# A change to a kernel

A Trainium2 kernel in raw Bass. Each change is traced through the code before it is run; then its result is given, and at the end why.

## The inputs

From the reference program:

~~~python
D_MODEL = 1024
BATCH = 1
SEQ = 256
DEPTH = 2
DEC_BATCH = 8
DEC_SEQ = 4
PAST_LEN = 256
PAGE_SIZE = 128
SSD_EXPAND = 2
D_INNER = SSD_EXPAND * D_MODEL
SSD_HEAD_DIM = 64
SSD_HEADS = D_INNER // SSD_HEAD_DIM
SSD_GROUPS = 8
SSD_HPG = SSD_HEADS // SSD_GROUPS
D_STATE = 128
CONV_WIDTH = 4
CONV_DIM = D_INNER + 2 * SSD_GROUPS * D_STATE
SSD_CHUNK = 128
ATTN_HEAD_DIM = 64
HEADS_PER_GROUP = 4
WINDOWS = (128, 512, 2048)
DILATIONS = (1, 4, 16)
N_DIL_GROUPS = 3
ATTN_HEADS = N_DIL_GROUPS * HEADS_PER_GROUP
ATTN_WIDTH = ATTN_HEADS * ATTN_HEAD_DIM
ATTN_OUT_WIDTH = HEADS_PER_GROUP * ATTN_HEAD_DIM
ATTN_BLOCK = 128
ATTN_SCALE = ATTN_HEAD_DIM ** -0.5
REL_BUCKETS = 32
REL_MAX_DIST = 2048
D_FF = 2816
FFN_RES = 0.5
NORM_EPS = 1e-6
IN_SIZES = (D_INNER, CONV_DIM, SSD_HEADS, ATTN_WIDTH, ATTN_WIDTH, ATTN_WIDTH, D_MODEL, D_MODEL)
IN_WIDTH = D_INNER + CONV_DIM + SSD_HEADS + 3 * ATTN_WIDTH + 2 * D_MODEL
kernel_name = 'hybrid_ssd_dilated_attn_decoder'
~~~

The reference program's inputs, by name, type and shape:

~~~text
x_prompt: float32 [1, 256, 1024]
x_sample: float32 [8, 4, 1024]
cache_kv_w128: float32 [2, 8, 128, 2, 4, 64]
cache_kv_w512: float32 [2, 8, 256, 2, 4, 64]
cache_kv_w2048: float32 [2, 8, 256, 2, 4, 64]
state_conv: float32 [2, 8, 3, 4096]
state_ssm: float32 [2, 8, 32, 64, 128]
rel_bias: float32 [32, 12]
ffn1_norm: float32 [2, 1024]
ffn1_w13: float32 [2, 1024, 5632]
ffn1_w2: float32 [2, 2816, 1024]
mix_norm: float32 [2, 1024]
w_in: float32 [2, 1024, 10528]
conv_w: float32 [2, 4, 4096]
conv_b: float32 [2, 4096]
dt_bias: float32 [2, 32]
a_log: float32 [2, 32]
d_skip: float32 [2, 32]
ssd_norm: float32 [2, 2048]
w_ssd_out: float32 [2, 2048, 1024]
w_attn_out: float32 [2, 256, 1024]
w_o: float32 [2, 1024, 1024]
ffn2_norm: float32 [2, 1024]
ffn2_w13: float32 [2, 1024, 5632]
ffn2_w2: float32 [2, 2816, 1024]
final_norm: float32 [1024]
~~~

## The kernel

This version passes the check below. Parts that the changes do not touch are left out, as marked.

~~~python
from contextlib import ExitStack
import numpy as np
import concourse.bass as bass
from concourse import mybir
F32 = mybir.dt.float32
F32R = mybir.dt.float32r
ALU = mybir.AluOpType
ACT = mybir.ActivationFunctionType
AX = mybir.AxisListType
P = 128
D = 1024
KD = D // P
TP = 256
NB, NT = 8, 4
TS = NB * NT
T = TP + TS
FF = 2816
KF = FF // P
DI = 2048
KI = DI // P
CONV = 4096
KC = CONV // P
CW = 4
HEADS = 32
HD = 64
NS = 128
G = 8
HPG = 4
# ... lines 29 to 32 left out
SCALE = HD ** -0.5
# ... lines 34 to 40 left out
PADDED = CW - 1 + TP + NB * (CW - 1 + NT)
SEQ0 = CW - 1 + TP
RUN = CW - 1 + NT
CONVED = PADDED - (CW - 1)
PITCH = 320
# ... lines 46 to 50 left out
CS_W = TP + TS + NB
# ... lines 52 to 55 left out
OFF_W = RUN * NT
# ... lines 57 to 80 left out
XBC_UNITS = 2 * PAIRS_XBC
assert XBC_START + sum(XBC_KEYS + XBC_SOFTMAX + XBC_PROMPT) + XBC_VALUES == KC
XBC_AHEAD = (KC - sum(XBC_PROMPT)) // 2 - 1
SIDE_TILES = 3 * G
def side_unit(n):
    return (True, n // 3) if n % 3 == 1 else (False, n - (n + 1) // 3)
def constants():
    f = np.float32
    i = np.arange(P)
    sq = np.zeros((P, 4, P), f)
    sq[:, 0] = np.eye(P)
    sq[:, 1] = 1
    sq[:, 2] = i[:, None] <= i[None]
    sq[:, 3] = i[:, None] > i[None]
    j = np.arange(TS)
    same = j[:, None] // NT == j[None] // NT
    small = np.zeros((TS, 6 * TS + NB), f)
# ... lines 98 to 104 stand in the diff
    line = np.zeros((32, NG, W_LINE), f)
    line_mask = np.full((HPG, NG, W_LINE), MASKED, f)
    d = 255 - np.arange(W_LINE)
    for g, dil in enumerate(DIL):
        ok = (d >= 0) & (d % dil == 0) & (d // dil <= REACH)
        line[bucket(np.maximum(d, 0))[ok], g, np.nonzero(ok)[0]] = 1
        line_mask[:, g, ok] = 0
    hot = np.zeros((P, OLD + NEW), f)
    mask = np.full((P, OLD + NEW), MASKED, f)
    row_q, row_b = i % NT, i // (HPG * NT)
    def key(col, q, dist):
        hot[32 * q + bucket(np.array(dist)), col] = 1
    col = 0
    for g, dil in enumerate(DIL):
        for n in range(KEYS[g]):
            at = n if g < 2 else 16 * (n // NT) + n % NT
            for q in range(NT):
# ... lines 122 to 126 left out
    for g, dil in enumerate(DIL):
        for n in range(TS):
            for q in range(NT):
                dist = q - n % NT
                if dist >= 0 and dist % dil == 0:
                    key(col, q, dist)
                    mask[(row_q == q) & (row_b == n // NT), col] = 0
            col += 1
    delta = np.zeros((P, P), f)
    delta[:] = (i[:, None] // 32) == (i[None] % NT)
    return {"c_square": sq, "c_small": small, "c_pick": pick, "c_line": line, "c_line_mask": line_mask,
            "c_hot": hot, "c_mask": mask, "c_delta": delta}
class Signal:
    def __init__(self, sem, per, credit=0):
        self.sem, self.per, self.credit = sem, per, credit
    def at(self, layer, n):
        return layer * self.per + (n + self.credit)
def trunk(nc, x_prompt, x_sample, cache_kv_w128, cache_kv_w512, cache_kv_w2048, state_conv, state_ssm,
# ... lines 145 to 150 left out
    assert DEPTH == 2
# ... lines 152 to 160 left out
    def place(name, shape, dt=F32, at=None):
        size = 4 * int(np.prod(shape[1:]))
        size += -size % 32
        if at is None:
            at = cursor[0]
            cursor[0] += size
        assert at + size <= 229344, (name, at + size)
        return nc.alloc_sbuf_tensor_at(name, shape, dt, offset=at)
# ... lines 169 to 178 left out
    ao_hi = place("attn_hi", [P, 2, T], F32R)
    ao_lo = place("attn_lo", [P, 2, T], F32R)
    attn_at = cursor[0]
    attn = place("attn", [P, 2, T])
    silu_z = place("silu_z", [P, 2, T], at=attn_at)
    bias_p = place("bias_prompt", [P, NG * HPG, 2 * P])
# ... lines 185 to 191 stand in the diff
    sgt_4 = small[:, 2 * TS + NB:]
    vec_a = place("vec_a", [P, P])
    vec_b = place("vec_b", [80, P])
    conv_wt = place("conv_wt", [P, CW * KC])
    vecs = place("vecs", [P, 80])
    V_CONVB, V_F1, V_MIX, V_F2, V_SSD, V_FIN = 0, 32, 40, 48, 56, 72
    rows3 = place("rows3", [P, 3, HEADS])
    a_head = place("a_head", [P, HEADS])
    skip = place("skip", [P, KI])
    eps = place("eps", [P, 1])
    warm = place("warm", [P, 1])
    q_diag = place("q_diag", [P, 2 * NG, NB, 2 * NT])
    dt_fm = place("dt_fm", [HEADS, TP + P], at=attn_at)
# ... lines 205 to 212 left out
    flat = place("flat", [P, KC, PITCH])
    h_hi = place("h_hi", [P, KF, T], F32R, at=F_AT)
    gates = flat[:, KI:2 * KI, 0:T]
    R1 = cursor[0]
    cursor[0] += 39168
    h_lo = place("h_lo", [P, KF, T], F32R, at=R1)
    qkv = place("qkv", [P, 18, T], at=R1)
    conv_in = place("conv_in", [NB * (CW - 1), CONV], at=R1 + 20736)
    kv_p = place("kv_p", [P, 2, NG, 2, 256], at=R1 + 20736)
    kv_s = place("kv_s", [TS, NG, 2, 256], at=R1 + 20736 + 12288)
    conv_out = place("conv_out", [27, CONV], at=R1)
    y_hi = place("y_hi", [P, KI, T], F32R, at=R1)
    y_lo = place("y_lo", [P, KI, T], F32R, at=R1 + 4 * KI * T)
    R2 = cursor[0]
    class Plan:
        def __init__(self, at):
            self.now = at
        def __call__(self, name, shape, dt=F32):
            size = 4 * int(np.prod(shape[1:]))
            size += -size % 32
            at, self.now = self.now, self.now + size
            return place(name, shape, dt, at=at)
    r = Plan(R2)
    x_in = r("x_in", [P, 2, D])
    xs_in = r("xs_in", [TS, D])
    rf = Plan(R1 + 4 * KF * T)
    lines = rf("lines", [HPG, NG, W_LINE])
    line_mask = rf("line_mask", [HPG, NG, W_LINE])
    rf = Plan(F_AT + 4 * KF * T)
# ... lines 242 to 244 left out
    delta = rf("delta", [P, NB, HPG, NT])
    rel4 = rf("rel4", [P, NG * HPG])
    rel_q = rf("rel_q", [P, NG, NB, HPG, NT])
    r = Plan(R2)
# ... lines 249 to 257 left out
    r = Plan(R2)
    kv_in = [r(f"kv_in{n}", [P, 4, 256]) for n in range(KV_BUFS)]
    sc_s = place("sc_s", [P, OLD + NEW], at=r.now)
# ... lines 261 to 264 left out
    r = Plan(R2 + 16384 + 2176)
    p_wide = r("p_wide", [P, 4, NB, 2 * HPG * NT])
    assert r.now <= R2 + 16384 + 2 * 3584
    o_rows = place("o_rows", [P, 256], at=R2 + 16384)
    r = Plan(R2)
# ... lines 270 to 272 left out
    acc = place("acc", [P, 2, PADDED], at=R1 + 4 * 12 * T)
    tails = place("tails", [P, KC, 9, CW - 1], at=R1 + 16384)
    assert 4 * KC * 27 + 16384 <= 4 * 18 * T
    r = Plan(R2)
    h0 = [r(f"h0_{n}", [P, NB, NS]) for n in range(3)]
    h0_t = r("h0_t", [P, NB, P])
    sums = r("sums", [P, HPG, 2, P])
# ... lines 280 to 293 stand in the diff
    off_t = r("off_t", [P, 2, P])
    h_end = r("h_end", [P, 2, NS])
    xdt_s = r("xdt_s", [P, 256])
    xdte_s = r("xdte_s", [P, 256])
    b_diag = r("b_diag", [P, 2, NS])
    cbm_s = r("cbm_s", [TS, TS])
# ... lines 300 to 305 stand in the diff
    print_free = 229344 - cursor[0]
    assert print_free > 24000
    ps = nc.alloc_psum_tensor("ps", [P, 8, 512], F32)
    with ExitStack() as ctx:
        def sem(name, per, credit=0):
            return Signal(ctx.enter_context(nc.semaphore(name)), per, credit)
# ... lines 312 to 364 left out
        kv_out = sem("kv_out", 16 * 6)
# ... lines 366 to 391 left out
        xbc_first = sem("xbc_first", XBC_UNITS)
        xbc_taken = sem("xbc_taken", KC)
        conv_ready = sem("conv_ready", XBC_UNITS)
        xbc_ready = sem("xbc_ready", XBC_UNITS)
        tails_ready = sem("tails_ready", XBC_UNITS)
        tails_turned = sem("tails_turned", 8)
        tails_copied = sem("tails_copied", 8)
        conv_done_out = sem("conv_done_out", 32)
        ssd_turned = sem("ssd_turned", G)
        b_ready = sem("b_ready", G)
        sums_in = sem("sums_in", 64 * G)
        seg_ready = sem("seg_ready", G)
        four_ready = sem("four_ready", G)
        b_turned = sem("b_turned", G)
        dec_ready = sem("dec_ready", G)
        e_ready = sem("e_ready", G)
        xdt_ready = sem("xdt_ready", G)
        m_ready = sem("m_ready", G)
        h_mid_product = sem("h_mid_product", G)
        h_mid_ready = sem("h_mid_ready", G)
        y_product = sem("y_product", G)
        y_read = sem("y_read", G)
        h_end_ready = sem("h_end_ready", G)
        h_end_out = sem("h_end_out", 16 * G)
        h0_in = [sem(f"h0_in{n}", 16) for n in range(3)]
# ... lines 417 to 423 stand in the diff
        h_new_out = [sem(f"h_new_out{n}", 16 * len(range(n, KI, 3))) for n in range(3)]
        side_first = sem("side_first", SIDE_TILES // 2)
        side_taken = sem("side_taken", SIDE_TILES)
        silu_z_ready = sem("silu_z_ready", G)
        z_used = sem("z_used", G)
# ... lines 429 to 442 left out
        TILE_B, TILE_C = KI, KI + G
# ... lines 444 to 446 left out
        def wait(eng, signal, layer, n):
            eng.wait_ge(signal.sem, signal.at(layer, n))
# ... lines 449 to 451 left out
        def _(sp):
# ... lines 453 to 470 left out
            sp.dma_start(pick[:], c_pick).then_inc(const_in.sem, 16)
# ... lines 472 to 493 left out
            with sp.Fori(0, DEPTH) as l:
                sp.wait_ge(rows_used.sem, l + 1)
                settle(sp)
                for n, v in enumerate((dt_bias, a_log, d_skip)):
                    sp.dma_start(rows3[:, n, :], v[bass.ds(l, 1)].broadcast_to((P, HEADS)))\
# ... lines 499 to 516 left out
                def cache(n):
# ... lines 518 to 530 left out
                    sp.dma_start(buf[0:64, 3, :], cache_kv_w2048[bass.ds(l, 1), b, :, kv]
                                 .rearrange("a (m r) h e -> (a m) r (h e)", r=16)[:, 0:NT])\
# ... lines 533 to 562 left out
                def decay_sums(g):
# ... lines 564 to 575 left out
                    for j in range(2):
                        sp.dma_start(e_sums[g % 2][64 * j:64 * j + 64],
                                     decay_dram[heads, P:].rearrange("(t j) c -> j t c", j=2)[j:j + 1]
                                     .broadcast_to((64, 2, E_W))).then_inc(sums_in.sem, 16)
                def side(n):
                    gate, j = side_unit(n)
                    unit(n % 2, m + (M_SIDE + n // 2), raw[n % 2][:].rearrange("p (k n) -> p k n", k=KD),
                         columns(w_in, l, (C_G if gate else C_Z) + 256 * j))
                def states(t):
                    settle(sp)
                    src = state_ssm[bass.ds(l, 1), :, 2 * t:2 * t + 2].rearrange("a b h p n -> (a h p) b n")
                    sp.dma_start(h0[t % 3][:], src).then_inc(h0_in[t % 3].sem, 16)
# ... lines 588 to 591 left out
                wait(sp, xbc_ready, l, XBC_UNITS)
# ... lines 593 to 630 left out
        def _(act):
# ... lines 632 to 634 left out
            def high_unit(s, m):
                act.wait_ge(raw_in[s].sem, m * 16 + 16)
                act.wait_ge(unit_done[s].sem, m + 1)
                act.activation(w_hi[s][:], raw[s][:], ACT.Copy).then_inc(hi_ready[s].sem, 1)
            def norm(l, n, ready, m):
# ... lines 640 to 648 left out
                for part in range(4):
                    tiles = slice(2 * part, 2 * part + 2)
                    wait(act, normed_part, l, part + 1)
                    act.activation(u_hi[:, tiles], full[:, tiles], ACT.Copy).then_inc(u_hi_ready.sem, 1)
            def high_half(s, m):
                act.wait_ge(raw_in[s].sem, m * 16 + 16)
                act.wait_ge(unit_done[s].sem, m + 1)
                act.activation(w_hi[s][:, 0:D], raw[s][:, 0:D], ACT.Copy).then_inc(hi_ready[s].sem, 1)
# ... lines 657 to 672 left out
            def swiglu(l, m0, n0):
# ... lines 674 to 686 left out
                act.activation(w_hi[0][:, D:], raw[0][:, D:], ACT.Copy).then_inc(early_hi.sem, 1)
# ... lines 688 to 691 left out
                act.activation(w_hi[0][:, 0:D], raw[0][:, 0:D], ACT.Copy).then_inc(hi_ready[0].sem, 1)
# ... lines 693 to 701 left out
            with act.Fori(0, DEPTH) as l:
# ... lines 703 to 717 left out
                act.activation(qkv[:, 0:2, :], ps[:, 2:4, 0:T], ACT.Copy).then_inc(evac[1].sem, 1)
                with act.Fori(1, PAIRS_QKV) as i:
                    for s in range(2):
                        high_unit(s, m + (M_QKV + 1 + i))
                        act.wait_ge(unit_done[s].sem, m + (M_QKV + 2 + i))
                        act.activation(qkv[:, bass.ds(i * 4 + (2 * s - 2), 2), :], ps[:, 2 * s:2 * s + 2, 0:T],
                                       ACT.Copy).then_inc(evac[s].sem, 1)
                def xbc_silu(n):
                    wait(act, conv_ready, l, n + 1)
                    tiles = slice(2 * n, 2 * n + 2)
                    act.activation(flat[:, tiles, 0:TP], acc[:, :, 0:TP], ACT.Silu)
                    act.activation(flat[:, tiles, TP:T].rearrange("p t (b c) -> p t b c", c=NT),
                                   acc[:, :, SEQ0:PADDED].rearrange("p t (b c) -> p t b c", c=RUN)
                                   [:, :, :, 0:NT], ACT.Silu).then_inc(xbc_ready.sem, 1)
                def xbc(q):
# ... lines 733 to 737 left out
                    act.activation(flat[:, q, SEQ0:PADDED].rearrange("p (b c) -> p b c", c=RUN)[:, :, CW - 1:],
                                   ps[:, bank, TP:T].rearrange("p (b c) -> p b c", c=NT), ACT.Copy)
                    act.activation(flat[:, q, CW - 1:SEQ0], ps[:, bank, 0:TP], ACT.Copy).then_inc(xbc_taken.sem, 1)
# ... lines 741 to 746 left out
                act.activation(dt_w[0][:], dt_w[1][:], ACT.Exp)
                act.activation(a_head[:], rows3[:, 1, :], ACT.Exp).then_inc(dt_exp_ready.sem, 1)
# ... lines 749 to 752 left out
                act.activation(sums_fm[:], ps[0:HEADS, 7, 0:CS_W], ACT.Copy).then_inc(sums_ready.sem, 1)
                act.activation(sums_tm[:, 0:2, :], ps[:, 4, 256:320].rearrange("p (c h) -> p c h", c=2), ACT.Copy)
                act.activation(sums_tm[0:TS, 2, :], ps[0:TS, 4, 320:352], ACT.Copy)
                act.activation(to_end[:], ps[:, 4, 128:256].rearrange("p (c h) -> p c h", c=4), ACT.Exp)\
# ... lines 757 to 759 left out
                def key_tiles(b):
                    wait(act, k_turned, l, b + 1)
                    act.activation(k_t[b % 2][:, 0, :], ps[:, 4 + 2 * (b % 2), 0:OLD], ACT.Copy)
                    act.activation(k_t[b % 2][:, 1, :], ps[:, 5 + 2 * (b % 2), 0:OLD], ACT.Copy)\
# ... lines 764 to 771 left out
                act.activation(st[:, 0:3, :], ps[:, 0, 0:3 * P].rearrange("p (k c) -> p k c", k=3), ACT.Copy)
                act.activation(st[0:64, 3, :], ps[0:64, 0, 3 * P:4 * P], ACT.Copy)
                act.activation(st_new[:], ps[0:TS, 1, 0:3 * P].rearrange("p (k c) -> p k c", k=3), ACT.Copy)\
# ... lines 775 to 778 left out
                act.activation(sc_s[:], sc_s[:], ACT.Exp, bias=stat_s[0][:], accum_out=stat_s[1][:])\
# ... lines 780 to 783 left out
                for n in range(2):
                    own, rows_b = slice(16 * n, 16 * n + 16), slice(4 * n, 4 * n + 4)
                    act.activation(p_wide[:, 0:3, rows_b, own],
                                   ps[:, 4, 0:3 * P].rearrange("p (k b c) -> p k b c", k=3, b=NB)[:, :, rows_b], ACT.Copy)
                    act.activation(p_wide[0:64, 3, rows_b, own],
                                   ps[0:64, 4, 3 * P:4 * P].rearrange("p (b c) -> p b c", b=NB)[:, rows_b], ACT.Copy)
                    last = act.activation(st_new[:].rearrange("p g (b n c) -> p g b n c", b=4, n=2)[:, :, :, n],
                                          ps[0:TS, 5, 0:3 * P].rearrange("p (g n b c) -> p g n b c", g=NG, n=2, b=4)
                                          [:, :, n], ACT.Copy)
# ... lines 793 to 795 left out
                def exponentials(n):
                    k = n % 2 + 1
                    wait(act, max_p_ready, l, n + 1)
                    act.activation(sc_p[n % 2][:, :, 0:k * P], sc_p[n % 2][:, :, 0:k * P], ACT.Exp,
# ... lines 800 to 802 left out
                for n in range(2 * HPG):
# ... lines 804 to 806 left out
                    act.activation(pt_p[n % 2][:, :, 0:k, :].rearrange("p g k c -> p k g c"), src[:, 0:k],
                                   ACT.Copy).then_inc(pt_p_ready.sem, 1)
# ... lines 809 to 812 left out
                xbc_silu(XBC_UNITS - 1)
                act.drain()
                for n in range(8):
                    wait(act, tails_turned, l, n + 1)
                    act.activation(conv_out[:, n * 512:(n + 1) * 512], ps[0:27, n, :], ACT.Copy)\
                        .then_inc(tails_copied.sem, 1)
                def side(q):
                    n, half = q // 2, q % 2
                    gate, j = side_unit(n)
                    if half:
                        act.wait_ge(unit_done[n % 2].sem, m + (M_SIDE + n // 2 + 2))
                    else:
                        wait(act, side_first, l, n + 1)
                    if not gate and not half and j:
                        wait(act, z_used, l, j)
                    dst = gates[:, 2 * j + half, :] if gate else silu_z[:, half, :]
                    act.activation(dst, ps[:, SIDE_BANK, 0:T], ACT.Copy).then_inc(side_taken.sem, 1)
                    if half and not gate:
                        act.drain()
                        act.activation(silu_z[:], silu_z[:], ACT.Silu).then_inc(silu_z_ready.sem, 1)
                def side_high(q):
                    high_unit(q // 2 % 2, m + (M_SIDE + q // 4 + 1))
# ... lines 835 to 849 stand in the diff
                    for c in range(2):
                        act.activation(b_tm[:, c, :], ps[:, 7, c * P:(c + 1) * P], ACT.Copy)
# ... lines 852 to 862 stand in the diff
                    if g:
# ... lines 864 to 878 stand in the diff
                    if n == 1:
                        for j in range(3):
                            wait(act, h_new_out[j], l, h_new_out[j].per)
                    act.activation(y_sq[:, 4 * n:4 * n + 4, :], flat[:, 4 * n:4 * n + 4, 0:T], ACT.Square)\
                        .then_inc(y_sq_ready.sem, 1)
# ... lines 884 to 906 left out
            for c in range(2):
                last = act.activation(y_out[:, c, :].rearrange("p (k c) -> p k c", k=2),
                                      ps[:, 2 * c:2 * c + 2, :], ACT.Copy)
            last.then_inc(end_copied.sem, 1)
        @block.vector
        def _(dve):
# ... lines 913 to 974 left out
            def swiglu(l, m0, n0, vectors=False):
                rinv_2 = rinv[:].unsqueeze(1).broadcast_to((P, 2, T))
# ... lines 977 to 1040 left out
            with dve.Fori(0, DEPTH) as l:
# ... lines 1042 to 1085 left out
                for half in range(2):
                    h = slice(64 * half, 64 * half + 64)
                    last = dve.tensor_copy(q_diag[h, :, :, NT * half:NT * half + NT],
                                           qkv[h, 0:6, TP:T].rearrange("p t (b q) -> p t b q", q=NT))
                last.then_inc(q_diag_ready.sem, 1)
                wait(dve, conv_state_turned, l, 1)
                dve.memset(flat[:, :, 0:CW - 1], 0.0)
                for t in range(0, KC, 16):
                    last = dve.tensor_copy(flat[:, t:t + 16, SEQ0:PADDED].rearrange("p t (b c) -> p t b c", c=RUN)
# ... lines 1095 to 1105 left out
                def xbc(n):
# ... lines 1107 to 1109 left out
                    dve.tensor_copy(tails[:, 2 * n:2 * n + 2], flat[:, 2 * n:2 * n + 2, TP:TP + 9 * RUN]
                                    .rearrange("p t (j c) -> p t j c", c=RUN)[:, :, :, 0:CW - 1])\
                        .then_inc(tails_ready.sem, 1)
                    if n:
                        wait(dve, xbc_ready, l, n)
                    for w in range(CW):
                        for t in range(2):
                            tile = 2 * n + t
                            src, dst = flat[:, tile, w:w + CONVED], acc[:, t, 0:CONVED]
# ... lines 1119 to 1181 left out
                for pair in range(2):
                    for half in range(2):
                        h = slice(64 * half, 64 * half + 64)
                        src = ps[h, 7, pair * P:(pair + 1) * P].rearrange("p (b n c) -> p n b c", b=4, n=2)
                        at = NT * (2 * pair + half)
                        last = dve.tensor_copy(attn[h, pair, TP:T].rearrange("p (n b q) -> p n b q", n=2, b=4),
                                               src[:, :, :, at:at + NT])
                last.then_inc(o_s_copied.sem, 1)
                for n in range(2 * HPG):
# ... lines 1191 to 1197 left out
                    if XBC_AHEAD + n < XBC_UNITS:
                        xbc(XBC_AHEAD + n)
                outputs(2 * HPG - 1)
                split(ao_hi[:], ao_lo[:], attn[:]).then_inc(attn_ready.sem, 1)
                wait(dve, to_end_ready, l, 1)
                wait(dve, kv_out, l, 16 * 6)
                def times_z(g):
                    wait(dve, silu_z_ready, l, g + 1)
# ... lines 1206 to 1226 stand in the diff
                def side_low(q):
                    low_unit(q // 2 % 2, m + (M_SIDE + q // 4 + 1))
                decays(0)
                for g in range(G):
                    heads = slice(HPG * g, HPG * g + HPG)
# ... lines 1232 to 1234 left out
                    for c in range(2):
                        dve.tensor_tensor(xdt[:, c, :].rearrange("p (h e) -> p h e", h=HPG),
                                          ps[:, c, 0:256].rearrange("p (h e) -> p h e", h=HPG),
                                          dt[:, c, heads].unsqueeze(2).broadcast_to((P, HPG, HD)), ALU.mult)
                        dve.tensor_tensor(cbm[:, c, :], ps[:, 3, c * P:(c + 1) * P], tri, ALU.mult)
                    dve.tensor_tensor(xdt_s[:].rearrange("p (h e) -> p h e", h=HPG),
                                      ps[:, 1, 256:512].rearrange("p (h e) -> p h e", h=HPG),
                                      dt[:, 2, heads].unsqueeze(2).broadcast_to((P, HPG, HD)), ALU.mult)
                    dve.tensor_tensor(cbm_s[:], ps[0:TS, 3, 256:256 + TS], tri_s, ALU.mult)
                    dve.drain()
                    for n, c in ((0, 0), (1, 1), (2, 0)):
                        dve.tensor_tensor(xdte[:, n, :].rearrange("p (h e) -> p h e", h=HPG),
                                          xdt[:, c, :].rearrange("p (h e) -> p h e", h=HPG),
                                          to_end[:, n, heads].unsqueeze(2).broadcast_to((P, HPG, HD)), ALU.mult)
                    dve.tensor_tensor(xdte_s[:].rearrange("p (h e) -> p h e", h=HPG),
                                      xdt_s[:].rearrange("p (h e) -> p h e", h=HPG),
                                      to_end[:, 3, heads].unsqueeze(2).broadcast_to((P, HPG, HD)), ALU.mult)\
                        .then_inc(xdt_ready.sem, 1)
                    if g:
# ... lines 1254 to 1269 stand in the diff
                    for t in range(2):
                        tile = 2 * g + t
                        d_t = skip[:, tile:tile + 1]
                        dve.scalar_tensor_tensor(out=flat[:, tile, 0:P], in0=flat[:, tile, 0:P], scalar=d_t,
# ... lines 1274 to 1286 stand in the diff
                    dve.tensor_tensor(off_s[:], off_s[:], y_s, ALU.add)
                    dve.drain()
                    for t in range(2):
                        tile = 2 * g + t
                        last = dve.scalar_tensor_tensor(out=flat[:, tile, TP:T], in0=flat[:, tile, TP:T],
# ... lines 1292 to 1295 left out
                    def new_state(t, j):
                        tile = 2 * g + t
                        for b in (2 * j, 2 * j + 1):
                            at = t * 256 + b % 2 * NS
                            last = dve.scalar_tensor_tensor(out=h0[tile % 3][:, b, :], in0=h0[tile % 3][:, b, :],
# ... lines 1301 to 1304 left out
                    new_state(1, 3).then_inc(state_read.sem, 1)
                    for t in range(2):
                        for j in range(3):
                            last = new_state(t, j)
                            if t:
                                last.then_inc(state_read.sem, 1)
                        dve.drain().then_inc(h_new_ready.sem, 1)
                side_low(3 * G - 1)
                dve.drain().then_inc(rows_used.sem, 1)
                times_z(G - 1)
                wait(dve, y_rms_ready, l, 1)
                wait(dve, conv_done_out, l, 32)
                wait(dve, h_end_out, l, 16 * G)
                for n in range(PAIRS_SO):
# ... lines 1319 to 1321 left out
                    for t in range(4 * n, 4 * n + 4):
                        dve.scalar_tensor_tensor(out=flat[:, t, 0:T], in0=flat[:, t, 0:T],
                                                 scalar=vecs[:, V_SSD + t:V_SSD + t + 1], in1=y_rms[:, t // 2, :],
                                                 op0=ALU.mult, op1=ALU.mult)
                    split(y_hi[:, tiles], y_lo[:, tiles], flat[:, tiles, 0:T]).then_inc(y_ready.sem, 1)
# ... lines 1327 to 1354 left out
        def _(pool):
# ... lines 1356 to 1366 left out
            for g in range(NG):
                last = pool.tensor_tensor(rel_q[:, g], delta[:], rel4[:, 4 * g:4 * g + 4].unsqueeze(1).unsqueeze(3)
                                          .broadcast_to((P, NB, HPG, NT)), ALU.mult)
# ... lines 1370 to 1381 left out
            with pool.Fori(0, DEPTH) as l:
# ... lines 1383 to 1394 left out
                pool.dma_start(conv_prompt[bass.ds(l, 1), 0].rearrange("a i c -> (a i) c"), conv_out[0:3, :])\
                    .then_inc(conv_done_out.sem, 16)
                pool.dma_start(conv_sample[bass.ds(l, 1)].rearrange("a b i c -> (a b i) c"), conv_out[3:27, :])\
                    .then_inc(conv_done_out.sem, 16)
                for g in range(G):
# ... lines 1400 to 1404 left out
                    for t in (2 * g, 2 * g + 1):
# ... lines 1406 to 1408 left out
                        pool.dma_start(dst, h0[t % 3][:]).then_inc(h_new_out[t % 3].sem, 16)
                    for t in range(2 * g + 3, min(2 * g + 5, KI)):
# ... lines 1411 to 1413 left out
                        pool.dma_start(h0[t % 3][:], src).then_inc(h0_later[t % 3].sem, 16)
# ... lines 1415 to 1420 left out
        def _(pe):
# ... lines 1422 to 1536 left out
            def turn(out, src):
                p = src.shape[0]
                return pe.transpose(out, src, square[0:p, 0, 0:p])
# ... lines 1540 to 1559 left out
            def turn_vectors():
                turn(ps[:, 4, T:T + P], vec_a[:])
                turn(ps[:, 5, T:T + 80], vec_b[:]).then_inc(vec_turned.sem, 1)
# ... lines 1563 to 1565 left out
            with pe.Fori(0, DEPTH) as l:
# ... lines 1567 to 1586 left out
                turn(ps[:, 4, 2 * HEADS:3 * HEADS], dt_fm[:, TP:]).then_inc(dt_turned.sem, 1)
# ... lines 1588 to 1669 left out
                for kt in range(4):
                    rows_k = P if kt < 3 else 64
                    turn(ps[:, 4, kt * P:kt * P + rows_k], st[0:rows_k, kt, :])
                for g in range(NG):
                    last = turn(ps[:, 5, g * TS:(g + 1) * TS], st_new[:, g, :])
# ... lines 1675 to 1678 left out
                for kt in range(4):
                    rows_k = P if kt < 3 else 64
                    turn(ps[0:rows_k, 4, kt * P:(kt + 1) * P], sc_s[:, kt * P:kt * P + rows_k])
                for g in range(NG):
                    last = turn(ps[0:TS, 5, g * P:(g + 1) * P], sc_s[:, OLD + g * TS:OLD + (g + 1) * TS])
# ... lines 1684 to 1703 left out
                def scores(n):
# ... lines 1705 to 1707 left out
                    half = slice(64 * (i % 2), 64 * (i % 2) + 64)
                    for g in range(NG):
                        tile = 2 * g + i // 2
                        bank, at = g // 2, (g % 2) * 256
                        last = pe.matmul(ps[:, bank, at:at + k * P], qkv[half, tile, c * P:(c + 1) * P],
                                         qkv[half, 6 + tile, 0:k * P], start=True, stop=True)
                    last.then_inc(sc_p_product.sem, 1)
                def mix(n):
                    i, c, k = n // 2, n % 2, n % 2 + 1
                    wait(pe, p_p_ready, l, n + 1)
                    for g in range(NG):
                        for kt in range(k):
                            last = turn(ps[:, 4 + kt, g * P:(g + 1) * P], sc_p[n % 2][:, g, kt * P:(kt + 1) * P])
# ... lines 1721 to 1724 left out
                    half = slice(64 * (i % 2), 64 * (i % 2) + 64)
                    for g in range(NG):
                        for kt in range(k):
                            last = pe.matmul(ps[half, 6 + n % 2, 0:P], kv_p[:, kt, g, 1, i * HD:(i + 1) * HD],
# ... lines 1729 to 1733 left out
                for pair in range(2):
                    last = turn(ps[:, 7, pair * P:(pair + 1) * P], o_rows[:, pair * P:(pair + 1) * P])
# ... lines 1736 to 1742 left out
                wait(pe, tails_ready, l, XBC_UNITS)
                wait(pe, xbc_taken, l, KC)
                wait(pe, attn_ready, l, 1)
                for n in range(8):
                    for t in range(4 * n, 4 * n + 4):
                        last = turn(ps[0:27, n, (t % 4) * P:(t % 4 + 1) * P],
                                    tails[:, t].rearrange("p j c -> p (j c)"))
                    last.then_inc(tails_turned.sem, 1)
                def fill(at, steps):
                    for i in range(at, at + steps):
                        q, k = divmod(i, KD)
                        n, s, half = q // 2, q // 2 % 2, q % 2
                        if k == 0 and q:
                            wait(pe, side_taken, l, q)
                        if k == 0 and not half:
                            pe.wait_ge(lo_ready[s].sem, m + (M_SIDE + n // 2 + 2))
                        last = product(ps[:, SIDE_BANK, 0:T], s, k * 256 + half * P, u_hi[:, k, :], u_lo[:, k, :],
                                       k == 0, k == KD - 1)
                        if k == KD - 1:
                            last.then_inc(unit_done[s].sem if half else side_first.sem, 1)
                    return at + steps
                filled = 0
                wait(pe, xbc_ready, l, XBC_UNITS)
                wait(pe, tails_copied, l, 8)
                for g in range(G):
                    fb, fc = flat[:, TILE_B + g, :], flat[:, TILE_C + g, :]
                    if g:
                        wait(pe, y_read, l, g)
                    for c in range(2):
                        for t in range(2):
                            turn(ps[:, c, t * P:(t + 1) * P], flat[:, 2 * g + t, c * P:(c + 1) * P])
                    for c in range(3):
                        cols = slice(c * P, (c + 1) * P) if c < 2 else slice(TP, T)
                        n = P if c < 2 else TS
                        pe.matmul(ps[0:n, 3, c * P:c * P + n], fb[:, cols], fc[:, cols], start=True, stop=True)
                    wait(pe, four_ready, l, g + 1)
                    for t in range(2):
                        last = turn(ps[:, 1, 256 + t * P:256 + (t + 1) * P], four[:, t].rearrange("p j c -> p (j c)"))
                    last.then_inc(ssd_turned.sem, 1)
                    if g:
                        wait(pe, state_read, l, 4 * g - 3)
# ... lines 1784 to 1806 stand in the diff
                                  stop=True)
                    for t in range(2):
                        out = ps[:, 7, 256 + t * P:256 + (t + 1) * P]
# ... lines 1810 to 1833 stand in the diff
                            rows_j = slice(TS * j, TS * j + TS)
# ... lines 1835 to 1841 stand in the diff
                panels(l, M_G, E_G, 1)
                for n in (3, 2, 1, 0):
                    wait(pe, y_sq_ready, l, 4 - n)
                    if n == 1:
                        wait(pe, evac[0], l, E_G + 1)
# ... lines 1847 to 1871 left out
            for c in range(2):
                for k in range(KD):
                    last = turn(ps[:, 2 * c + k // 4, (k % 4) * P:(k % 4 + 1) * P], full[:, k, c * P:(c + 1) * P])
            last.then_inc(end_turned.sem, 1)
            for k in range(KD):
                last = turn(ps[0:TS, 5 + k // 4, (k % 4) * P:(k % 4 + 1) * P], full[:, k, TP:T])
# ... lines 1878 to 1882 left out
def _outs(depth):
    return [(1, TP, D), (NB, NT, D),
            (depth, 1, 128, 2, 4, HD), (depth, 1, 256, 2, 4, HD), (depth, 1, 256, 2, 4, HD),
            (depth, 1, CW - 1, CONV), (depth, 1, HEADS, HD, NS),
            (depth, NB, NT, 2, 4, HD), (depth, NB, NT, 2, 4, HD), (depth, NB, NT, 2, 4, HD),
            (depth, NB, CW - 1, CONV), (depth, NB, HEADS, HD, NS)]
def build(nc, inputs):
    arrays, args = {}, []
    given = {name: np.ascontiguousarray(inputs[name]) for name in _INS}
    given.update(constants())
    for name, a in given.items():
        arrays[f"in_{name}_dram"] = a
        args.append(nc.dram_tensor(f"in_{name}_dram", a.shape, mybir.dt.from_np(a.dtype), kind="ExternalInput").ap())
    outs = _outs(given["w_in"].shape[0])
    for i, shape in enumerate(outs):
        args.append(nc.dram_tensor(f"out_{i}_dram", shape, F32, kind="ExternalOutput").ap())
# ... lines 1899 to 1907 left out
~~~

## The check

Each version is built for the chip and then run in the instruction-level simulator with its race detector on. The run must end, and the outputs must be finite and agree with the reference within bounds. A version can fail by a data race, a semaphore race, a deadlock, NaN or inf, wrong values, a read of memory that it has not written, or a refusal by the build. The simulator fills memory that was never written with NaN and refuses most reads of bytes that still belong to an earlier tile. The race detector takes semaphore waits and drains, with what follows from them, as order. Queue order serves between TensorE's matmuls and transposes, except in the row-tile case below; on another engine it does not order a compute instruction's write after an earlier compute instruction's read, whatever the distance. It also counts as data races, when nothing orders them, two engines on one PSUM bank and 32-partition quadrant, reads included; two matmuls from different row tiles of one tiling mode into one bank and quadrant; and two Pool instructions in which different Q7 cores both read or both write the same 16 partitions, the cores being counted from each operand's start partition. A wait on an engine's compute instruction covers its earlier compute instructions. Most reads of SBUF or PSUM bytes last written under another tensor's name are refused, padding included.

## Change 1, to the kernel above

~~~diff
--- before.py
+++ after.py
@@ -98,7 +98,11 @@
     small[:, :TS] = same & (j[:, None] <= j[None])
     small[:, TS:TS + NB] = j[:, None] // NT == np.arange(NB)[None]
     small[:, TS + NB:] = np.tile(same & (j[:, None] > j[None]), (1, 5))
-    pick = (i[:, None] % TS // NT == 2 * (i[:, None] // TS) + np.arange(2)[None]).astype(f)
+    pick = np.zeros((P, 2 + 2 * TS), f)
+    pick[:, 0:2] = i[:, None] % TS // NT == 2 * (i[:, None] // TS) + np.arange(2)[None]
+    for half in range(2):
+        own = (i[:, None] % TS == j[None]) & (j[None] // NT == 4 * half + i[:, None] // TS)
+        pick[:, 2 + half * TS:2 + half * TS + TS] = own
     def bucket(d):
         big = 16 + np.floor(np.log(np.maximum(d, 1) / 16.0) / np.log(128.0) * 16 + 1e-9).astype(int)
         return np.where(d < 16, d, np.minimum(big, 31))
@@ -185,7 +189,7 @@
     bias_s = place("bias_sample", [P, OLD + NEW])
     square = place("square", [P, 4, P])
     small = place("small", [TS, 6 * TS + NB])
-    pick = place("pick", [P, 2])
+    pick = place("pick", [P, 2 + 2 * TS])
     ident, ones, tri, sgt = (square[:, n, :] for n in range(4))
     tri_sel_s, sel_s, tri_s, sgt_s = (small[:, 0:TS + NB], small[:, TS:TS + NB], small[:, 0:TS],
                                       small[:, TS + NB:2 * TS + NB])
@@ -280,14 +284,14 @@
     e_sums = [r(f"e_sums{n}", [P, 2, E_W]) for n in range(2)]
     sums_s = r("sums_s", [TS, HPG, TS + NB])
     r = Plan(R1 + 33024)
-    dec = [r(f"dec{n}", [P, HPG, P]) for n in range(2)]
+    dec = [[r(f"dec{n}", [P, HPG, P]) for n in range(2)]]
     four = r("four", [P, 3, 4, TS])
-    dec_s = r("dec_s", [TS, HPG, TS])
+    dec_s = [r("dec_s", [TS, HPG, TS])]
     assert r.now <= R2
     r = Plan(R1 + 16384)
     b_tm = r("b_tm", [P, 2, NS])
     xdte = r("xdte", [P, 3, 256])
-    e_off = r("e_off", [P, 2, P])
+    e_off = [r("e_off", [P, 2, P])]
     xdt = r("xdt", [P, 2, 256])
     cbm = r("cbm", [P, 2, P])
     h_mid = r("h_mid", [P, 256])
@@ -300,6 +304,12 @@
     e_s = [r(f"e_s{n}", [P, 2, TS + NB]) for n in range(2)]
     off_s = r("off_s", [P, 2, TS])
     assert r.now <= R1 + 33024, r.now - R1
+    r = Plan(R1)
+    r_rows = r("r_rows", [P, 2, 2 * P])
+    dec.append([r(f"dec_odd{n}", [P, HPG, P]) for n in range(2)])
+    dec_s.append(r("dec_s_odd", [TS, HPG, TS]))
+    e_off.append(r("e_off_odd", [P, 2, P]))
+    assert r.now <= R1 + 16384
     y_sq = place("y_sq", [P, KI, T], at=R2 + 4 * 1152)
     y_rms = place("y_rms", [P, G, T], at=R2 + 4 * 4 * T)
     merged = place("merged", [P, KD, T], at=R2)
@@ -417,7 +427,9 @@
         h0_later = [sem(f"h0_later{n}", 16 * (len(range(n, KI, 3)) - 1)) for n in range(3)]
         h0_turned = sem("h0_turned", KI)
         h0_t_ready = sem("h0_t_ready", KI)
-        h0_product = sem("h0_product", KI)
+        r_product = sem("r_product", G)
+        r_ready = sem("r_ready", G)
+        h0_product = sem("h0_product", G)
         state_product = sem("state_product", G)
         state_read = sem("state_read", 4 * G)
         h_new_ready = sem("h_new_ready", KI)
@@ -835,15 +847,27 @@
                 def decay_exps(g):
                     wait(act, seg_ready, l, g + 1)
                     for c in range(2):
-                        last = act.activation(dec[c][:], dec[c][:], ACT.Exp)
+                        last = act.activation(dec[g % 2][c][:], dec[g % 2][c][:], ACT.Exp)
                     last.then_inc(dec_ready.sem, 1)
-                    act.activation(dec_s[:], dec_s[:], ACT.Exp)
+                    act.activation(dec_s[g % 2][:], dec_s[g % 2][:], ACT.Exp)
                     wait(act, sums_in, l, 64 * (g + 1))
-                    act.activation(e_off[:], e_sums[g % 2][:, :, 0:P], ACT.Exp)
+                    act.activation(e_off[g % 2][:], e_sums[g % 2][:, :, 0:P], ACT.Exp)
                     if g >= 2:
                         wait(act, state_read, l, 4 * (g - 1))
                     act.activation(e_s[g % 2][:], e_sums[g % 2][:, :, P:], ACT.Exp).then_inc(e_ready.sem, 1)
+                def copies_of_four(g):
+                    if g == 0:
+                        wait(act, xbc_ready, l, XBC_UNITS)
+                    act.activation(four[:, 0:2], flat[:, 2 * g:2 * g + 2, TP:T].unsqueeze(2)
+                                   .broadcast_to((P, 2, 4, TS)), ACT.Copy)
+                    act.activation(four[:, 2], flat[:, TILE_B + g, TP:T].unsqueeze(1).broadcast_to((P, 4, TS)),
+                                   ACT.Copy).then_inc(four_ready.sem, 1)
+                def turned_state(tile):
+                    wait(act, h0_turned, l, tile + 1)
+                    act.activation(h0_t[:], ps[:, 4:6, :].rearrange("p j (b c) -> p (j b) c", b=4), ACT.Copy)\
+                        .then_inc(h0_t_ready.sem, 1)
                 wait(act, kv_out, l, 16 * 6)
+                copies_of_four(0)
                 decay_exps(0)
                 for g in range(G):
                     wait(act, b_turned, l, g + 1)
@@ -852,11 +876,13 @@
                     for n in range(2):
                         last = act.activation(b_diag[:, n, :], ps[:, 7, 256:384], ACT.Copy, scale=pick[:, n:n + 1])
                     last.then_inc(b_ready.sem, 1)
+                    turned_state(2 * g)
                     if g and g % 2 == 0:
                         side_high(3 * g - 1)
                     side(3 * g)
                     wait(act, h_mid_product, l, g + 1)
                     act.activation(h_mid[:], ps[:, 7, 0:256], ACT.Copy).then_inc(h_mid_ready.sem, 1)
+                    turned_state(2 * g + 1)
                     if g % 2:
                         side_high(3 * g)
                     wait(act, y_product, l, g + 1)
@@ -864,15 +890,18 @@
                         wait(act, h_end_out, l, 16 * g)
                     act.activation(h_end[:], ps[:, 7, 256:512].rearrange("p (t n) -> p t n", t=2), ACT.Copy)\
                         .then_inc(h_end_ready.sem, 1)
-                    for t in range(2):
-                        wait(act, h0_turned, l, 2 * g + t + 1)
-                        act.activation(h0_t[:], ps[:, 4:6, :].rearrange("p k (b c) -> p (k b) c", c=P), ACT.Copy)\
-                            .then_inc(h0_t_ready.sem, 1)
-                        if t and g + 1 < G:
-                            decay_exps(g + 1)
-                        side(3 * g + 1 + t)
-                        if t == 0 and g % 2 == 0:
-                            side_high(3 * g + 1)
+                    if g == 0:
+                        wait(act, conv_done_out, l, 32)
+                    wait(act, r_product, l, g + 1)
+                    act.activation(r_rows[:], ps[:, 6, :].rearrange("p (t c) -> p t c", t=2), ACT.Copy)\
+                        .then_inc(r_ready.sem, 1)
+                    side(3 * g + 1)
+                    if g + 1 < G:
+                        copies_of_four(g + 1)
+                        decay_exps(g + 1)
+                    if g % 2 == 0:
+                        side_high(3 * g + 1)
+                    side(3 * g + 2)
                 side_high(3 * G - 1)
                 wait(act, z_used, l, G)
                 for n in (3, 2, 1, 0):
@@ -1206,21 +1235,16 @@
                     rows_y = flat[:, 2 * g:2 * g + 2, 0:T]
                     dve.tensor_tensor(rows_y, rows_y, silu_z[:], ALU.mult).then_inc(z_used.sem, 1)
                 def decays(g):
-                    if g == 0:
-                        wait(dve, xbc_ready, l, XBC_UNITS)
-                    else:
-                        wait(dve, b_turned, l, g)
-                    dve.tensor_copy(four[:, 0:2], flat[:, 2 * g:2 * g + 2, TP:T].unsqueeze(2).broadcast_to((P, 2, 4, TS)))
-                    dve.tensor_copy(four[:, 2], flat[:, TILE_B + g, TP:T].unsqueeze(1).broadcast_to((P, 4, TS)))\
-                        .then_inc(four_ready.sem, 1)
+                    if g == 1:
+                        wait(dve, conv_done_out, l, 32)
                     wait(dve, sums_in, l, 64 * (g + 1))
                     for c in range(2):
                         for h in range(HPG):
-                            dve.tensor_scalar(dec[c][:, h, :], sums[:, h, c, :],
+                            dve.tensor_scalar(dec[g % 2][c][:, h, :], sums[:, h, c, :],
                                               sums_tm[:, c, HPG * g + h:HPG * g + h + 1], 0.0,
                                               ALU.subtract, ALU.min)
                     for h in range(HPG):
-                        last = dve.tensor_scalar(dec_s[:, h, :], sums_s[:, h, 0:TS],
+                        last = dve.tensor_scalar(dec_s[g % 2][:, h, :], sums_s[:, h, 0:TS],
                                                  sums_tm[0:TS, 2, HPG * g + h:HPG * g + h + 1], 0.0,
                                                  ALU.subtract, ALU.min)
                     last.then_inc(seg_ready.sem, 1)
@@ -1254,16 +1278,22 @@
                         times_z(g - 1)
                     wait(dve, dec_ready, l, g + 1)
                     for c in range(2):
-                        dve.tensor_tensor(dec[c][:], dec[c][:], cbm[:, c, :].unsqueeze(1).broadcast_to((P, HPG, P)),
+                        dve.tensor_tensor(dec[g % 2][c][:], dec[g % 2][c][:],
+                                          cbm[:, c, :].unsqueeze(1).broadcast_to((P, HPG, P)),
                                           ALU.mult)
                     wait(dve, e_ready, l, g + 1)
-                    dve.tensor_tensor(dec_s[:], dec_s[:], cbm_s[:].unsqueeze(1).broadcast_to((TS, HPG, TS)), ALU.mult)\
+                    dve.tensor_tensor(dec_s[g % 2][:], dec_s[g % 2][:],
+                                      cbm_s[:].unsqueeze(1).broadcast_to((TS, HPG, TS)), ALU.mult)\
                         .then_inc(m_ready.sem, 1)
+                    if g + 1 < G:
+                        decays(g + 1)
                     if g and g % 2 == 0:
                         side_low(3 * g - 1)
+                    if g % 2:
+                        side_low(3 * g)
                     wait(dve, y_product, l, g + 1)
                     off = ps[:, 1, 0:256].rearrange("p (t c) -> p t c", t=2)
-                    dve.tensor_tensor(off_t[:], off, e_off[:], ALU.mult)
+                    dve.tensor_tensor(off_t[:], off, e_off[g % 2][:], ALU.mult)
                     dve.drain()
                     dve.tensor_tensor(off_t[:], off_t[:], ps[:, 0, 256:512].rearrange("p (t c) -> p t c", t=2), ALU.add)
                     dve.drain()
@@ -1274,13 +1304,9 @@
                                                  in1=ps[:, 0, t * P:(t + 1) * P], op0=ALU.mult, op1=ALU.add)
                         dve.scalar_tensor_tensor(out=flat[:, tile, P:TP], in0=flat[:, tile, P:TP], scalar=d_t,
                                                  in1=off_t[:, t, :], op0=ALU.mult, op1=ALU.add)
-                    if g % 2:
-                        side_low(3 * g)
-                    if g + 1 < G:
-                        decays(g + 1)
                     if g % 2 == 0:
                         side_low(3 * g + 1)
-                    wait(dve, h0_product, l, 2 * g + 2)
+                    wait(dve, h0_product, l, g + 1)
                     y_s, old = (ps[:, 3, at:at + 2 * TS].rearrange("p (t c) -> p t c", t=2) for at in (320, 384))
                     dve.tensor_tensor(off_s[:], old, e_s[g % 2][:, :, 0:TS], ALU.mult)
                     dve.drain()
@@ -1784,23 +1810,47 @@
                     for c in range(2):
                         turn(ps[:, 7, c * P:(c + 1) * P], fb[:, c * P:(c + 1) * P])
                     turn(ps[:, 7, 256:384], four[:, 2].rearrange("p j c -> p (j c)")).then_inc(b_turned.sem, 1)
-                    filled = fill(filled, 8)
+                    filled = fill(filled, 4)
+                    def turn_state(tile):
+                        if tile < 3:
+                            wait(pe, h0_in[tile], l, 16)
+                        else:
+                            wait(pe, h0_later[tile % 3], l, 16 * (tile // 3))
+                        for b in range(NB):
+                            last = turn(ps[:, 4 + b // 4, (b % 4) * P:(b % 4 + 1) * P], h0[tile % 3][:, b, :])
+                        last.then_inc(h0_turned.sem, 1)
+                    def state_rows(t):
+                        wait(pe, h0_t_ready, l, 2 * g + t + 1)
+                        of_part = h0_t[:].rearrange("p (f j) c -> p j f c", j=4)
+                        for j in range(4):
+                            last = pe.matmul(ps[TS * j:TS * j + TS, 6, t * 256:(t + 1) * 256], fc[:, TP:T], of_part[:, j],
+                                             start=True, stop=True)
+                        return last
+                    if g:
+                        wait(pe, state_read, l, 4 * g - 1)
+                    turn_state(2 * g)
+                    filled = fill(filled, 4)
                     wait(pe, xdt_ready, l, g + 1)
                     wait(pe, b_ready, l, g + 1)
                     pe.matmul(ps[:, 7, 0:256], b_tm[:, 0, :], xdte[:, 0, :], start=True, stop=True)\
                         .then_inc(h_mid_product.sem, 1)
+                    if g:
+                        wait(pe, state_read, l, 4 * g)
+                    state_rows(0)
+                    turn_state(2 * g + 1)
+                    filled = fill(filled, 4)
                     wait(pe, m_ready, l, g + 1)
                     for c in range(2):
                         for h in range(HPG):
                             half = slice(64 * (h % 2), 64 * (h % 2) + 64)
                             at = c * 256 + (h // 2) * P
-                            pe.matmul(ps[half, 0, at:at + P], xdt[:, c, h * HD:(h + 1) * HD], dec[c][:, h, :],
+                            pe.matmul(ps[half, 0, at:at + P], xdt[:, c, h * HD:(h + 1) * HD], dec[g % 2][c][:, h, :],
                                       start=True, stop=True)
                     for h in range(HPG):
                         half = slice(64 * (h % 2), 64 * (h % 2) + 64)
                         at = 320 + (h // 2) * TS
-                        pe.matmul(ps[half, 3, at:at + TS], xdt_s[0:TS, h * HD:(h + 1) * HD], dec_s[:, h, :], start=True,
-                                  stop=True)
+                        pe.matmul(ps[half, 3, at:at + TS], xdt_s[0:TS, h * HD:(h + 1) * HD], dec_s[g % 2][:, h, :],
+                                  start=True, stop=True)
                     wait(pe, h_mid_ready, l, g + 1)
                     for t in range(2):
                         pe.matmul(ps[:, 1, t * P:(t + 1) * P], h_mid[:, t * P:(t + 1) * P], fc[:, P:TP], start=True,
@@ -1810,24 +1860,15 @@
                         pe.matmul(out, xdte[:, 2, t * P:(t + 1) * P], b_tm[:, 0, :], start=True, stop=False)
                         last = pe.matmul(out, xdte[:, 1, t * P:(t + 1) * P], b_tm[:, 1, :], start=False, stop=True)
                     last.then_inc(y_product.sem, 1)
-                    if g:
-                        wait(pe, state_read, l, 4 * g)
+                    state_rows(1).then_inc(r_product.sem, 1)
+                    filled = fill(filled, 4)
+                    wait(pe, r_ready, l, g + 1)
                     for t in range(2):
-                        tile = 2 * g + t
-                        if tile < 3:
-                            wait(pe, h0_in[tile], l, 16)
-                        else:
-                            wait(pe, h0_later[tile % 3], l, 16 * (tile // 3))
-                        for b in range(NB):
-                            last = turn(ps[:, 4 + b // 4, (b % 4) * P:(b % 4 + 1) * P], h0[tile % 3][:, b, :])
-                        last.then_inc(h0_turned.sem, 1)
-                        filled = fill(filled, 3 if t else 8)
-                        wait(pe, h0_t_ready, l, tile + 1)
-                        for b in range(NB):
-                            at = 384 + t * TS + b * NT
-                            last = pe.matmul(ps[:, 3, at:at + OFF_W], h0_t[:, b, :],
-                                             fc[:, TP + b * NT:TP + b * NT + OFF_W], start=True, stop=True)
-                        last.then_inc(h0_product.sem, 1)
+                        out = ps[:, 3, 384 + t * TS:384 + (t + 1) * TS]
+                        for f in range(2):
+                            last = pe.matmul(out, r_rows[:, t, f * P:(f + 1) * P], pick[:, 2 + f * TS:2 + (f + 1) * TS],
+                                             start=f == 0, stop=f == 1)
+                    last.then_inc(h0_product.sem, 1)
                     wait(pe, h_end_ready, l, g + 1)
                     for t in range(2):
                         for j in range(4):
@@ -1835,7 +1876,7 @@
                             last = pe.matmul(ps[:, 4 + j, t * 256:(t + 1) * 256], xdte_s[rows_j, t * P:(t + 1) * P],
                                              b_diag[rows_j].rearrange("p x n -> p (x n)"), start=True, stop=True)
                     last.then_inc(state_product.sem, 1)
-                    filled = fill(filled, 5)
+                    filled = fill(filled, 8)
                 wait(pe, y_read, l, G)
                 wait(pe, state_read, l, 4 * G)
                 wait(pe, side_taken, l, SIDE_TILES)
~~~

### Trace

1. The hunks in order.
   - `pick` grows from [P,2] to [P,66]; columns 2.. hold two 32-column selection matrices.
   - `dec`, `dec_s` and `e_off` become lists of two. The odd copies and `r_rows` sit at R1..R1+16384.
   - New semaphores are `r_product` and `r_ready` (per G). `h0_product` goes from KI to G.
   - ScalarE takes over the `four` copies (`copies_of_four`) and the h0_t copies (`turned_state`), and adds an `r_rows` copy from bank 6.
   - VectorE's `decays(g+1)` moves ahead of the `y_product` wait. The `four` copies leave it, and `side_low(3*g)` moves up.
   - TensorE turns the states earlier (banks 4, 5), runs `state_rows` into bank 6, and selects with `pick` into bank 3. The fills become 4+4+4+4+8.

2. Fill count. Before: 8+8+3+5 = 24 steps per group. After: 4+4+4+4+8 = 24. SIDE_TILES·KD = 24·8 = 192 = 8·24, so the totals agree.

3. Space at R1. `r_rows` takes 2·256·4 = 2048. `dec_odd` takes 2·(4·128·4 = 2048) = 4096. `dec_s_odd` takes 4·32·4 = 512. `e_off_odd` takes 1024. The sum is 7680 < 16384. `pick` adds 256 bytes to the cursor; the check `print_free > 24000` and the R2 plans cannot be totalled, and the growth is small.

4. Does the R1 region still hold live data? `conv_out` is [27, CONV] at R1, 16384 bytes, read by the Pool DMAs counted in `conv_done_out` (32). ScalarE writes `r_rows` after `wait(act, conv_done_out, l, 32)` at g = 0. VectorE writes `dec_odd` in `decays(1)` after its own wait for 32. ScalarE's `decay_exps(1)` follows both. `qkv` is also at R1 (18·288·4 = 20736 bytes); its readers include TensorE's scores and matmuls. VectorE waits on conv_done_out, whose DMA followed `tails_copied`, itself after `tails_turned` on TensorE, after the attention matmuls; the conv_out write over qkv already needed that order. `y_hi` at R1 is written later, by VectorE after `y_rms_ready`. Its TensorE readers of `r_rows` and `dec` come before `y_read`/`h0_product`, which VectorE waited on. ScalarE's exps on `e_off` and `dec_s` precede `e_ready`. Closed.

5. `four`: is the move to ScalarE ordered? `copies_of_four(0)` waits `xbc_ready` at XBC_UNITS, ScalarE's own signal, so flat is written; the `kv_out` wait precedes it, so kv_p/kv_s bytes in R1+33024 are free (20736+12288 = 33024: `four` lies after kv_s begins). VectorE also waited kv_out for `dec`. For g+1: TensorE's readers of `four` for g are the turns before `ssd_turned` and `b_turned`. ScalarE waited `b_turned` g+1 at the group head, so the write after read is ordered. The source flat tiles 2(g+1).. TP:T are untouched by VectorE until group g+1's y work; VectorE's later write of tile 2g+2 at TP:T waits `h0_product`, and TensorE reached that after `four_ready`. Closed.

6. Who reads `tails` bytes at R1+16384..? That region's owners are unchanged in this diff apart from timing. `h0_t` in R2 was already ScalarE-written. Old order: the first h0_t write came after group 0's `y_product`; now it comes after `b_turned`. Its bytes lie in R2 among earlier attention scratch, whose last readers precede `attn_ready`, which TensorE waited on before turning anything. Closed.

7. Banks 4–5 in `turn_state(2g)`. The previous use is the group g-1 state product in banks 4..7, read by VectorE's `new_state`. VectorE's order is `new_state(0,3)`, `new_state(1,3)` first, the latter incrementing state_read to 4(g-1)+1 = 4g-3. Then t=0, j=0..2 carry no increment, and t=1, j=0,1,2 carry 4g-2, 4g-1, 4g. The wait for 4g-1 therefore covers j=0 and j=1 at t=1, hence banks 4 and 5 for both t. Bank 7 is covered by 4g-3. Bank 6 (j=2) needs 4g, and `state_rows(0)` is preceded by `wait(pe, state_read, l, 4 * g)`. Closed.

8. At g = 0, who last used banks 4–6? The tails turns use `ps[0:27, n]` for n 0..7, and TensorE waits `tails_copied` 8. SIDE_BANK's value is left out. Banks 0, 1, 3, 7, 4, 5, 6 are used by the group, so bank 2 is the one remaining. Under that reading, `fill` does not collide.

9. Can `turn_state(2g+1)` overwrite banks 4–5 while ScalarE reads 2g? `state_rows(0)` first waits `h0_t_ready` 2g+1, the increment on the copy. Closed. Can `turned_state(2g+1)` overwrite `h0_t` while `state_rows(0)` reads it? ScalarE waits `h0_turned` 2g+2, incremented by a transpose issued after those matmuls; TensorE completes in program order. At the next group, `turned_state(2g+2)` follows `state_rows(1)` the same way. The state product into banks 4.. comes after `h0_t_ready` for both (state_rows(1) waited on it). Closed.

10. Bank 6, row and column tiles. `state_rows` output starts at partition 32j, with M = TS = 32 and K = 128: `fc[:, TP:T]` is [128,32]. All four are column tiles of one full row, in different quadrants, so there is no row-tile clash. Operand `of_part = h0_t.rearrange("p (f j) c -> p j f c", j=4)[:, j]` gives [P, 2, 128], N = 256, and columns f·128+c, with b = 4f+j. `out` is [32, 256] and matches in size; a 3-D moving operand against a 2-D output has equal counts, and whether the builder minds is not shown. Each t uses its own 256 columns of bank 6, and `start=True` clears that quadrant's bits only, which no open group needs.

11. Values. Row p = 32j+q' of r_rows[t][f·128+m] = Σ_n C[n, q']·h0[b=4f+j][m, n] (h0_t is [n, b, (h p)]). The selection sums over p: `own` is 1 where p%32 == column and column//4 == 4·half + p//32. So column c with batch 4f+j picks row 32j+c of half f. out[m, c] = C(c)·h0[b(c)]. This equals the old product. The pick columns 2+f·32 match, and `i[:, None] // TS` is 0..3. The old matmul's OFF_W overlap overwrites are gone. `sp.dma_start(pick[:], c_pick)` moves the whole shape; c_pick's DRAM comes from the array shape. OFF_W is kept as an unused name or otherwise.

12. Bank 3 columns 384..448, accumulation `start=f == 0`: the groups for t=0 and t=1 are sequential, each complete before the next begins. The dec_s outputs at 320..384 are closed groups. Does VectorE read bank 3 meanwhile? Its `cbm`, `cbm_s` reads precede `xdt_ready`, which TensorE waited. Reads of `y_s`, `old` wait `h0_product` g+1. The half-row matmuls have K = 128 or 32 and differ by columns; the `xdt_s` ones use K = 32 at row 0, then K = 128 selection matmuls write the same bank. These are the same sort as before (dec_s, then K=128 h0 products). Between them lie waits on `h_mid_ready` and `r_ready`, and the latter follows a later matmul's completion. Closed.

13. `ps[:,0]`: VectorE reads bank 0 and 1 after `y_product`. TensorE then writes bank 6, SIDE_BANK, 3, 4–7: none is 0 or 1 until `y_read`. ScalarE reading bank 7 (`h_end`) before the state product writes bank 7: `h_end_ready` wait remains. ScalarE reads bank 6 for `r_rows` before the state product: `r_ready` is waited. Does the next group's write of `r_rows` race TensorE reads? ScalarE waits `r_product` g+2, after those matmuls in order.

14. `decays(g+1)` early: it writes `dec[(g+1)%2]`, last read by TensorE in group g-1, and VectorE has seen `y_product` g. `dec_s` likewise. Its source sums: `sums_in` 64(g+2) is loaded by `decay_sums(g+1)`, whose lines are largely left out; `sums` and `sums_s` are single, `e_sums` double. SyncE's wait for overwriting presumably rests on `seg_ready` or e_ready; reading of `e_sums[(g+1)%2]`'s prior content by `e_off` and `e_s` is done at `e_ready` g. `e_s[g%2]` overwriting waits state_read 4(g-1).

15. Does `decay_exps(g+1)` race `e_off[(g+1)%2]` read by VectorE in group g-1? ScalarE is after `r_product` g+1, hence after TensorE's `y_read` g wait in group g; the state_read line is g-1 as well. Ordered.

16. Deadlock, group 0. TensorE turns, `b_turned`, fill(4), turn_state(0), fill(4) reach step 8, then `xdt_ready`. ScalarE copies b, turns 0, then `side(0)` waits side_first 1: it needs fill step 8, done. `h_mid`. TensorE `state_rows(0)`, turn 1, fill to 12. Step 8 is q=1, k=0: waits side_taken 1, given by side(0) before `h_mid`. ScalarE turned_state(1), `y_product`. TensorE state_rows(1), fill to 16 (q=1 finishes, unit_done), r_ready. ScalarE r_rows, side(1), copies, decay_exps(1) waits seg_ready 2: VectorE ran decays(1) before y_product. side_high(1) writes the high half; VectorE side_low(1) after y work. TensorE needs r_ready only, then h_end_ready, then fill 8 from step 16: q=2, waits `side_taken` 2 and lo_ready for unit 1. VectorE `side_low(1)` precedes its h0_product wait. side(2) after. Closed.
   - Group 1 starts at step 24: q=3, side(3) after turned_state(2). TensorE's `turn_state(2)` waits state_read 3; VectorE reaches it once `state_product` 1 is issued, which precedes. fill finishes q=3 at step 32. Tile h0_in[2] loads early.
   - `turn_state(3)` needs `h0_later[0]`, from Pool after h_new_ready of tile 0: VectorE's first `h_new_ready` drain in group 0. Tile 2g+1 = 3 is loaded in Pool's g=0 loop. VectorE group 1 `side_low(3)` now before y_product requires low inputs and unit_done for q=3 or an earlier unit, and ScalarE `side_high(3)` before y_product, after turned_state(3). unit q//4: TensorE finished q=3 before `xdt_ready`. Closed: TensorE's side unit for the next q=4 at step 32 needs side_taken 4, from side(3), before h_mid; and lo_ready from side_low(3): VectorE does it after m_ready and decays(2). decays(2) needs sums_in 192, dependent on seg_ready/e_ready(1), already given. TensorE's fill of 32..35 comes before `m_ready`; VectorE reaches side_low without TensorE. High comes from ScalarE after turned_state(3), needing `h0_turned` 4, issued before that fill. Closed.
   - Group 2: steps 48..; q=6 filled to 52, then 56. `side_low(5)` at g=2 sits after m_ready; TensorE's fill for q=6 (unit n=3) needs lo_ready produced by side_low(3·1+... = 5 → q//4 = 1). Units: side_low(q) serves unit q//4+1 in pairs: q=1→M_SIDE+1, 3→+1 other slot, 5→+2, 7→+2.

17. Step 16 last line needs exactness: `low_unit(q // 2 % 2, m + (M_SIDE + q // 4 + 1))` with q=1 refills slot 0 for n=2; q=3 refills slot 1 for n=3; q=5 refills slot 0 for n=4. n=3 begins at q=6, step 48, which needs side_low(3), done in group 1. n=2 begins at q=4, step 32, which needs side_low(1), done in group 0. n=4 begins at q=8, step 64, in group 2's last fill (64..71); side_low(5) is done in group 2 before y_product. n=5 begins at q=10, step 80, in group 3 (72..95), needing side_low(7), done in group 2. All are met.

18. Weighing. No printed line yields a failure. The riskiest access is `state_rows` into bank 6 after VectorE's reads, closed by `wait(pe, state_read, l, 4 * g)`; the left-out SyncE waits in `decay_sums` and the bank number of SIDE_BANK are the residue. The forecast is a pass.

Verdict before the run: it passes the check (chance of passing: 72 in 100).

### Result

The version passed the check. It also gave the right result on a Trainium2 chip.

## Why change 1 passed

A near version failed with a data race:

~~~text
RaceCondition: Single-core race (core 0)
WRITE(four_154) without proper synchronization with prior op READ(kv_s_95) that updates kv_out to 96, but this WRITE only waited on kv_out >= 0. The prior op is SDMA packets on SWDGE queue 0 (qPoolDynamic) engines 0,1,2,3,4,5,6,7,8,9,10,11,12,13,14,15 (#19 on engine 0).
Prior Instruction I-4202 :  PL DMACopy out=[dt.float32@out_9_dram_set:R[Pool_tmp_4192][[512, 32], [1, 512]], R64[Pool_bcreg1_lo:Pool_bcreg1_hi]] in=[dt.float32@kv_s_95_set+1024:[[1536, 32], [1, 512]], R64[Pool_bcreg1_lo:Pool_bcreg1_hi]] queue=qPoolDynamic mode=Copy oob_is_err=True cce_op=AluOpType.bypass single_packet=False ant_dge_precooked=False  update:S[kv_out]+=16
[cut]
~~~

From that version to this one:

~~~diff
--- before.py
+++ after.py
@@ -867,6 +867,6 @@
                     act.activation(h0_t[:], ps[:, 4:6, :].rearrange("p j (b c) -> p (j b) c", b=4), ACT.Copy)\
                         .then_inc(h0_t_ready.sem, 1)
+                wait(act, kv_out, l, 16 * 6)
                 copies_of_four(0)
-                wait(act, kv_out, l, 16 * 6)
                 decay_exps(0)
                 for g in range(G):
~~~

The delicate place is ScalarE's first write of `four`. `kv_s` starts at R1+33024 and holds 3·2·256·4 = 6144 bytes. `four` starts after two 2048-byte `dec` buffers, at R1+37120, and holds 1536 bytes a partition, so on the 32 partitions of `kv_s` all of it lies inside that buffer. The `kv_s` rows leave by DMA on Pool's queue, and here ScalarE learns that these reads have ended from their completion increments on `kv_out`.

Before the change VectorE wrote `four` in `decays`, behind `wait(dve, kv_out, l, 16 * 6)`. The copy now runs on ScalarE, which needs its own wait: `wait(act, kv_out, l, 16 * 6)` stands before `copies_of_four(0)`. The wait inside that function, on `xbc_ready`, counts ScalarE's own work and says nothing of the DMAs.

The near version swaps those two lines. Its message names a write of `four_154` against the read of `kv_s_95` by a DMA that brings `kv_out` to 96 = 16·6, with the write having waited only for `kv_out >= 0`. The DMA's source begins at `kv_s_95_set+1024` with a row of 1536. Read as elements, this is the third group, bytes 4096 to 6143 of `kv_s`, and `four` is bytes 4096 to 5631.

The deciding rule, that semaphore waits give order, comes from the check and the message.

The trace in hindsight. The forecast was right. Step 5 decided it: it places the `kv_out` wait ahead of `copies_of_four(0)` and ties it to the bytes of `kv_s`. Step 18 named `state_rows` in bank 6 as riskiest; the near run points to `four`.

Step 1 says that ScalarE takes over the h0_t copies; the removed lines show that ScalarE already made them, as step 6 says, and only the `four` copies came from VectorE.

Step 4: "y_read/h0_product, which VectorE waited on". The printed waits on `y_read` are TensorE's; VectorE waits `h0_product`.

Step 16: q=4 needs "lo_ready from side_low(3)". q=4 is n=2, slot 0, filled by `side_low(1)`. It also gives q=6 (n=3) to "= 5"; the right call is `side_low(3)`. Step 17 has both right.

Steps 4, 6, 8 and 14 rested partly on left-out lines: the `conv_out` chain, the scratch readers, SIDE_BANK and the waits in `decay_sums`. The pass settles these doubts for the simulator, and the chip run gave right values.

To carry over. When a copy moves to another engine, check that this engine waits, before its first write, for the DMAs still reading any buffer whose bytes overlap the destination; a wait left on the former engine, or one on the new engine's own signal, does not by itself cover them.
